# Weight-block prefetch policy, deferred conv-gate tail in the FFN, and wider use of the reduced-product projection in mixer A

A Trainium2 kernel in Tile, reviewed for correctness before it was run.

## The reference

~~~python
import math
import jax
import jax.numpy as jnp
from jax import lax
import numpy as np
D_MODEL = 2048
BATCH = 1
SEQ = 256
DEPTH = 2
N_MIXERS = 2
N_A_LAYERS = (DEPTH + 1) // 2
N_B_LAYERS = DEPTH // 2
EPS = 1e-6
NEG = -1e30
A_HEAD_DIM = 128
A_HEADS_PER_GROUP = 4
A_PATTERNS = ((128, 1), (512, 4), (2048, 16))
A_N_GROUPS = len(A_PATTERNS)
A_HEADS = A_HEADS_PER_GROUP * A_N_GROUPS
A_QKV_W = A_HEADS * A_HEAD_DIM
A_OUT_W = A_HEADS_PER_GROUP * A_HEAD_DIM
QBLK = 128
CHUNK = 128
B_GROUPS = 12
B_GROUP_W = 128
B_W = B_GROUPS * B_GROUP_W
MEM_LEN = 256
MEM_HEADS = 4
MEM_HEAD_DIM = 128
MEM_W = MEM_HEADS * MEM_HEAD_DIM
A_IN = 3 * A_QKV_W + MEM_W
A_OUT_IN = A_OUT_W + MEM_W
B_IN = 2 * B_W + MEM_W
B_OUT_IN = B_W + MEM_W
FF = 5632
CONV_W = 3
kernel_name = "hybrid_dilated_sgu_memory_encoder"
def rmsnorm(x, g):
    xf = x.astype(jnp.float32)
    y = xf * lax.rsqrt(jnp.mean(xf * xf, axis=-1, keepdims=True) + EPS)
    return (y * g.astype(jnp.float32)).astype(x.dtype)
def alibi_slopes():
    return (2.0 ** (-8.0 * (np.arange(A_HEADS) + 1) / A_HEADS)).astype(np.float32)
def dilated_window_attention(q, k, v, dilation, n_side, slopes):
    B, S, H, E = q.shape
    L = S // dilation
    nblk = -(-L // QBLK)
    Lp = nblk * QBLK
    W = QBLK + 2 * n_side
    qs = q.reshape(B, L, dilation, H, E)
    ks = k.reshape(B, L, dilation, H, E)
    vs = v.reshape(B, L, dilation, H, E)
    qb = jnp.pad(qs, ((0, 0), (0, Lp - L), (0, 0), (0, 0), (0, 0)))
    qb = qb.reshape(B, nblk, QBLK, dilation, H, E)
    pad_k = ((0, 0), (n_side, n_side + Lp - L), (0, 0), (0, 0), (0, 0))
    kp = jnp.pad(ks, pad_k)
    vp = jnp.pad(vs, pad_k)
    idx = np.arange(nblk)[:, None] * QBLK + np.arange(W)[None, :]
    kb = kp[:, idx]
    vb = vp[:, idx]
    s = jnp.einsum('bnqrhe,bnkrhe->bnrhqk', qb.astype(jnp.float32),
                   kb.astype(jnp.float32)) * (E ** -0.5)
    rel = np.arange(W)[None, :] - n_side - np.arange(QBLK)[:, None]
    band = np.abs(rel) <= n_side
    jk = np.arange(nblk)[:, None] * QBLK - n_side + np.arange(W)[None, :]
    valid = (jk >= 0) & (jk < L)
    mask = band[None, :, :] & valid[:, None, :]
    dist = (np.abs(rel) * dilation).astype(np.float32)
    alibi = -slopes[:, None, None] * dist[None]
    s = s + alibi[None, None, None]
    s = jnp.where(mask[None, :, None, None], s, NEG)
    lse = jax.nn.logsumexp(s, axis=-1)
    p = jnp.exp(s - lse[..., None])
    o = jnp.einsum('bnrhqk,bnkrhe->bnqrhe', p, vb.astype(jnp.float32))
    o = o.reshape(B, Lp, dilation, H, E)[:, :L].reshape(B, S, H, E)
    lse = lse.transpose(0, 1, 4, 2, 3).reshape(B, Lp, dilation, H)[:, :L].reshape(B, S, H)
    return o, lse
def mixer_a(proj):
    B, S, _ = proj.shape
    qkv = proj.reshape(B, S, 3, A_N_GROUPS, A_HEADS_PER_GROUP, A_HEAD_DIM)
    slopes_all = jnp.asarray(alibi_slopes())
    outs, lses = [], []
    for g, (window, dilation) in enumerate(A_PATTERNS):
        n_side = (window // 2) // dilation
        sl = slopes_all[g * A_HEADS_PER_GROUP:(g + 1) * A_HEADS_PER_GROUP]
        o, l = dilated_window_attention(qkv[:, :, 0, g], qkv[:, :, 1, g],
                                        qkv[:, :, 2, g], dilation, n_side, sl)
        outs.append(o)
        lses.append(l)
    outs = jnp.stack(outs)
    wts = jax.nn.softmax(jnp.stack(lses), axis=0)
    comb = jnp.sum(wts[..., None] * outs, axis=0)
    return comb.reshape(B, S, A_OUT_W).astype(proj.dtype)
def mixer_b(proj_uv, v_norm_g, w_s, s_bias):
    B, S, _ = proj_uv.shape
    uv = jax.nn.gelu(proj_uv, approximate=False)
    u, v = uv[..., :B_W], uv[..., B_W:]
    v = rmsnorm(v, v_norm_g)
    vc = v.reshape(B, S // CHUNK, CHUNK, B_GROUPS, B_GROUP_W)
    mixed = jnp.einsum('gpq,bcqge->bcpge', w_s, vc) + s_bias.T[None, None, :, :, None]
    return u * mixed.reshape(B, S, B_W)
def memory_cross_attention(qm, mem_n, w_kv):
    B, S, _ = qm.shape
    M = mem_n.shape[1]
    kv = jnp.einsum('bmd,df->bmf', mem_n, w_kv).reshape(B, M, 2, MEM_HEADS, MEM_HEAD_DIM)
    q = qm.reshape(B, S, MEM_HEADS, MEM_HEAD_DIM).astype(jnp.float32)
    k = kv[:, :, 0].astype(jnp.float32)
    v = kv[:, :, 1].astype(jnp.float32)
    s = jnp.einsum('bshe,bmhe->bhsm', q, k) * (MEM_HEAD_DIM ** -0.5)
    p = jax.nn.softmax(s, axis=-1)
    o = jnp.einsum('bhsm,bmhe->bshe', p, v)
    return o.reshape(B, S, MEM_W).astype(qm.dtype)
def conv_ffn(h, w_up, conv_w, conv_b, w_down):
    a = jnp.einsum('bsd,df->bsf', h, w_up)
    ap = jnp.pad(a, ((0, 0), (1, 1), (0, 0)))
    a = ap[:, :-2] * conv_w[0] + ap[:, 1:-1] * conv_w[1] + ap[:, 2:] * conv_w[2] + conv_b
    gate, val = a[..., :FF], a[..., FF:]
    return jnp.einsum('bsf,fd->bsd', jax.nn.gelu(gate, approximate=False) * val, w_down)
def setup_inputs(seed: int = 0) -> dict:
    key = jax.random.key(seed)
    ks = jax.random.split(key, 20)
    def nrm(k, shape, scale):
        return jax.random.normal(k, shape, jnp.float32) * scale
    D = D_MODEL
    return {
        "x": nrm(ks[0], (BATCH, SEQ, D), 1.0),
        "mem": nrm(ks[1], (BATCH, MEM_LEN, D), 1.0),
        "mix_norm_g": 1.0 + nrm(ks[2], (DEPTH, D), 0.02),
        "ffn_norm_g": 1.0 + nrm(ks[3], (DEPTH, D), 0.02),
        "mem_norm_g": 1.0 + nrm(ks[4], (DEPTH, D), 0.02),
        "w_mem_kv": nrm(ks[5], (DEPTH, D, 2 * MEM_W), D ** -0.5),
        "a_w_in": nrm(ks[6], (N_A_LAYERS, D, A_IN), D ** -0.5),
        "a_w_out": nrm(ks[7], (N_A_LAYERS, A_OUT_IN, D), A_OUT_IN ** -0.5),
        "b_w_in": nrm(ks[8], (N_B_LAYERS, D, B_IN), D ** -0.5),
        "b_v_norm_g": 1.0 + nrm(ks[9], (N_B_LAYERS, B_W), 0.02),
        "b_w_s": nrm(ks[10], (N_B_LAYERS, B_GROUPS, CHUNK, CHUNK), CHUNK ** -0.5),
        "b_s_bias": 1.0 + nrm(ks[11], (N_B_LAYERS, B_GROUPS, CHUNK), 0.02),
        "b_w_out": nrm(ks[12], (N_B_LAYERS, B_OUT_IN, D), B_OUT_IN ** -0.5),
        "ffn_w_up": nrm(ks[13], (DEPTH, D, 2 * FF), D ** -0.5),
        "ffn_conv_w": nrm(ks[14], (DEPTH, CONV_W, 2 * FF), CONV_W ** -0.5),
        "ffn_conv_b": nrm(ks[15], (DEPTH, 2 * FF), 0.02),
        "ffn_w_down": nrm(ks[16], (DEPTH, FF, D), FF ** -0.5),
        "final_norm_g": 1.0 + nrm(ks[17], (D,), 0.02),
    }
def reference(x, mem, mix_norm_g, ffn_norm_g, mem_norm_g, w_mem_kv, a_w_in, a_w_out,
              b_w_in, b_v_norm_g, b_w_s, b_s_bias, b_w_out, ffn_w_up, ffn_conv_w,
              ffn_conv_b, ffn_w_down, final_norm_g):
    for i in range(DEPTH):
        h = rmsnorm(x, mix_norm_g[i])
        mem_n = rmsnorm(mem, mem_norm_g[i])
        j = i // N_MIXERS
        if i % N_MIXERS == 0:
            proj = jnp.einsum('bsd,df->bsf', h, a_w_in[j])
            tok = mixer_a(proj[..., :3 * A_QKV_W])
            mem_out = memory_cross_attention(proj[..., 3 * A_QKV_W:], mem_n, w_mem_kv[i])
            w_out = a_w_out[j]
        else:
            proj = jnp.einsum('bsd,df->bsf', h, b_w_in[j])
            tok = mixer_b(proj[..., :2 * B_W], b_v_norm_g[j], b_w_s[j], b_s_bias[j])
            mem_out = memory_cross_attention(proj[..., 2 * B_W:], mem_n, w_mem_kv[i])
            w_out = b_w_out[j]
        cat = jnp.concatenate([tok, mem_out], axis=-1)
        x = x + jnp.einsum('bsf,fd->bsd', cat, w_out)
        h = rmsnorm(x, ffn_norm_g[i])
        x = x + conv_ffn(h, ffn_w_up[i], ffn_conv_w[i], ffn_conv_b[i], ffn_w_down[i])
    return rmsnorm(x, final_norm_g)
_drawn_inputs = setup_inputs
def setup_inputs(seed=0):
    import zlib
    import numpy as np
    out = dict(_drawn_inputs(seed))
    spreads = {}
    factors = {'mix_norm_g': 3.373,
     'mem_norm_g': 8.0,
     'b_v_norm_g': 27.246,
     'b_s_bias': 29.713,
     'final_norm_g': 7.958,
     'ffn_norm_g': 8.0,
     'ffn_conv_b': 8.0}
    for name, (base, spread) in spreads.items():
        noise = np.random.default_rng([zlib.crc32(name.encode()), seed]).standard_normal(out[name].shape)
        drawn = base * np.exp(spread * noise) if base else spread * noise
        out[name] = jnp.asarray(drawn.astype(out[name].dtype))
    for name, factor in factors.items():
        out[name] = (out[name] * factor).astype(out[name].dtype)
    return out
~~~

## The kernel before

This version passed the check below.

~~~python
from contextlib import ExitStack
from functools import partial
import concourse.bass as bass
import concourse.tile as tile
from concourse import mybir
from concourse._compat import with_exitstack
from concourse.masks import make_identity
F16 = mybir.dt.float16
F32 = mybir.dt.float32
I32 = mybir.dt.int32
AF = mybir.ActivationFunctionType
ALU = mybir.AluOpType
AX = mybir.AxisListType
P = 128
T = 256
D = 2048
KD = D // P
FF = 5632
FT = FF // P
KC = 4
KB = 8
FG = 512
PW = 2 * P
EPS = 1e-6
NEG = -1e30
NH = 4
NG = 3
BG = 12
E_SCALE = 128 ** -0.5
SLOPES = [2.0 ** (-8.0 * (i + 1) / 12) for i in range(12)]
DILATION = (1, 4, 16)
SIDE = (64, 64, 64)
SW = 64.0
S_CAT = (1.0, 0.25)
S_ACT = 0.125
S_QKV = 16.0
S_P = 16384.0
PIECES, FINE = 1, 4
CX = 4096.0
UP_FORM = (False, True)
IN_FORM = (False, True)
DOWN_K = 32
WARM = (36, 32, 36, 24)
AHEAD = 1
C_MEM, C_MIX, C_FFN, C_FIN, C_BV, C_CW, C_CB = 0, 32, 64, 96, 112, 124, 124 + 528
C_ALL = C_CB + 176
@with_exitstack
def trunk(ctx: ExitStack, tc: tile.TileContext, xT, memT, par, w, wsT, sbias, out):
    nc = tc.nc
    V, S, PE = nc.vector, nc.scalar, nc.tensor
    pool = ctx.enter_context(tc.tile_pool(name="pool", bufs=1))
    wraw = ctx.enter_context(tc.tile_pool(name="wraw", bufs=3))
    wsp = ctx.enter_context(tc.tile_pool(name="wsp", bufs=3))
    wsum = ctx.enter_context(tc.tile_pool(name="wsum", bufs=2))
    tmp = ctx.enter_context(tc.tile_pool(name="tmp", bufs=2))
    acc = ctx.enter_context(tc.tile_pool(name="acc", bufs=3, space=bass.MemoryType.PSUM))
    accb = ctx.enter_context(tc.tile_pool(name="accb", bufs=2, space=bass.MemoryType.PSUM))
    misc = ctx.enter_context(tc.tile_pool(name="misc", bufs=3, space=bass.MemoryType.PSUM))
    x = pool.tile([P, KD, T], F32, name="x")
    xs = pool.tile([P, KD, 2 * T], F16, name="xs")
    xu = pool.tile([P, KD, 2 * T], F16, name="xu")
    prm = pool.tile([P, C_ALL], F32, name="prm")
    ident = pool.tile([P, P], F32, name="ident")
    ident16 = pool.tile([P, P], F16, name="ident16")
    ones = pool.tile([P, P], F32, name="ones")
    busy = pool.tile([P, P], F16, name="busy")
    rm = pool.tile([P, 2], F32, name="rm")
    rmb = pool.tile([P, T], F32, name="rmb")
    km = pool.tile([P, NH, 2 * T], F16, name="km")
    own = {}
    pending = []
    fine = [0]
    def step():
        if pending:
            pending.pop(0)()
    rings = {"raw": [wraw] * 3, "whi": [wsp] * 3}
    more, turns = {}, {"raw": 0, "whi": 0}
    def next_of(name, dtype, ffn=False):
        r = more.get(name, rings[name]) if ffn else rings[name]
        turns[name] = (turns[name] + 1) % len(r)
        return r[turns[name]].tile([P, KC * FG], dtype, name=name)
    plan, ready = [], {}
    def block(*key):
        if key in ready:
            parts = ready.pop(key)
        else:
            assert not plan or plan.pop(0) == key
            parts = (block_t if len(key) == 5 else block_n)(*key)
        while plan and len(ready) < AHEAD:
            k = plan.pop(0)
            ready[k] = (block_t if len(k) == 5 else block_n)(*k)
        step()
        return parts
    def blocks_of(nk, kb):
        return [(k0, min(kb, nk - k0)) for k0 in range(0, nk, kb)]
    def planned(name, pairs, nk, form=lambda g: 0, kb=KB):
        plan.extend((name, g, k0, kc, k0 < form(g)) for g in pairs for k0, kc in blocks_of(nk, kb))
    def planned_n(name, groups):
        plan.extend((name, g, c) for g in groups for c in range(KD // KC))
    def block_n(name, g, c, loads=1, beside=None):
        pieces = FINE if fine[0] > 0 else PIECES
        fine[0] -= 1
        raw = next_of("raw", F32)
        hi = next_of("whi", F16)
        lo = wsp.tile([P, KC * FG], F16, name="wlo")
        src = w[name][g, c].rearrange("p k f -> p (k f)")
        for n in range(loads):
            if beside is not None:
                beside(n)
            f = slice(n * KC * FG // loads, (n + 1) * KC * FG // loads)
            nc.sync.dma_start(out=raw[:, f], in_=src[:, f])
        for n in range(pieces):
            f = slice(n * KC * FG // pieces, (n + 1) * KC * FG // pieces)
            S.activation(hi[:, f], raw[:, f], AF.Copy, scale=SW)
            V.scalar_tensor_tensor(lo[:, f], raw[:, f], SW, hi[:, f], op0=ALU.mult, op1=ALU.subtract)
        return hi.rearrange("p (k f) -> p k f", k=KC), lo.rearrange("p (k f) -> p k f", k=KC)
    def block_t(name, g, k0, kc, form):
        ffn = name[:2] in ("up", "do")
        pieces = max(1, FINE * kc // KB) if fine[0] > 0 else PIECES
        fine[0] -= 1
        raw = next_of("raw", F32, ffn)
        hi = next_of("whi", F16, ffn)
        lo = wsp.tile([P, KC * FG], F16, name="wlo")
        n = 2 * kc * P
        src = w[name][g, k0 * P * PW:(k0 + kc) * P * PW].rearrange("(p x) -> p x", p=P)
        rows = [z[:, :n].rearrange("p (j f) -> p j f", j=2) for z in (raw, hi, lo)]
        nc.sync.dma_start(out=raw[:, :n], in_=src)
        tiles = [z[:, :n].rearrange("p (j k f) -> p j k f", j=2, k=kc) for z in (hi, lo)]
        if not form:
            for i in range(pieces):
                f = slice(i * kc * P // pieces, (i + 1) * kc * P // pieces)
                r, h, l = (z[:, :, f] for z in rows)
                S.activation(h, r, AF.Copy, scale=SW)
                V.scalar_tensor_tensor(l, r, SW, h, op0=ALU.mult, op1=ALU.subtract)
            return tiles
        r, h, l = rows
        s2 = wsum.tile([P, KB * P], F16, name="ws2")
        s41 = wsum.tile([P, KC * FG], F16, name="ws41")
        S.activation(hi[:, :n], raw[:, :n], AF.Copy, scale=SW)
        S.activation(raw[:, :n], raw[:, :n], AF.Copy, scale=SW * CX)
        V.scalar_tensor_tensor(l[:, 0, :], h[:, 0, :], -CX, r[:, 0, :], op0=ALU.mult, op1=ALU.add)
        V.scalar_tensor_tensor(l[:, 1, :], h[:, 1, :], -1.0 - CX, r[:, 1, :], op0=ALU.mult, op1=ALU.add)
        V.tensor_tensor(s2[:, :n // 2], l[:, 1, :], l[:, 0, :], op=ALU.subtract)
        V.tensor_tensor(s41[:, :n].rearrange("p (j f) -> p j f", j=2), h,
                        s2[:, :n // 2].unsqueeze(1).to_broadcast([P, 2, n // 2]), op=ALU.add)
        return tiles + [s2[:, :n // 2].rearrange("p (k f) -> p k f", k=kc),
                        s41[:, :n].rearrange("p (j k f) -> p j k f", j=2, k=kc)]
    def project_t(name, g, act, nk, evac, sums=None, form=0, before=None, kb=KB):
        a = acc.tile([P, FG], F32, name="acc")
        b = accb.tile([P, FG], F32, name="accb") if form else None
        done = [0, 0]
        blocks = blocks_of(nk, kb)
        last = [blocks[-1][0] + blocks[-1][1], min(form, nk)]
        def mm(bank, at, n, weights, moving, stop=False):
            PE.matmul((a, b)[bank][:, at:at + n], weights, moving, start=done[bank] == 0, stop=stop)
            done[bank] = 1
        for c, (k0, kc) in enumerate(blocks):
            if before is not None:
                before(c)
            parts = block(name, g, k0, kc, k0 < form)
            hi, lo = parts[:2]
            end = k0 + kc == nk
            if k0 < form:
                s2, s41 = parts[2:]
                for k in range(kc):
                    mm(0, 0, T, hi[:, 0, k, :], act(k0 + k)[:, :T])
                    mm(0, 0, P, hi[:, 0, k, :], act(k0 + k)[:, T:T + P])
                step()
                for k in range(kc):
                    mm(0, T, T, hi[:, 1, k, :], act(k0 + k)[:, :T])
                    mm(0, T, P, hi[:, 1, k, :], sums(k0 + k)[:, 3 * P:])
                stop = k0 + kc == last[1]
                for k in range(kc):
                    mm(1, 0, P, lo[:, 0, k, :], act(k0 + k)[:, :P])
                for k in range(kc):
                    mm(1, P, P, lo[:, 1, k, :], sums(k0 + k)[:, 2 * P:3 * P])
                for k in range(kc):
                    mm(1, 3 * P, P, s2[:, k, :], sums(k0 + k)[:, P:2 * P])
                for k in range(kc):
                    mm(1, 2 * P, P, s41[:, 1, k, :], sums(k0 + k)[:, :P], stop=stop and k == kc - 1)
                for k in range(kc):
                    mm(0, P, P, s41[:, 0, k, :], act(k0 + k)[:, T + P:], stop=end and k == kc - 1)
                continue
            for j in range(2):
                if j == 1:
                    step()
                for k in range(kc):
                    mm(0, j * T, T, hi[:, j, k, :], act(k0 + k)[:, :T])
                    mm(0, j * T, T, hi[:, j, k, :], act(k0 + k)[:, T:])
                for k in range(kc):
                    mm(0, j * T, T, lo[:, j, k, :], act(k0 + k)[:, :T], stop=end and j == 1 and k == kc - 1)
        if not form:
            evac(g, a.rearrange("p (j t) -> p j t", j=2))
            return
        r = tmp.tile([P, FG], F32, name="wr", bufs=1)
        v = tmp.tile([P, P], F32, name="wv", bufs=1)
        S.activation(r[:, :P], b[:, :P], AF.Copy)
        V.tensor_tensor(v, b[:, 3 * P:], r[:, :P], op=ALU.add)
        V.tensor_tensor(r[:, P:3 * P].rearrange("p (a t) -> p a t", a=2), b[:, P:3 * P].rearrange("p (a t) -> p a t", a=2),
                        v.unsqueeze(1).to_broadcast([P, 2, P]), op=ALU.add)
        V.tensor_tensor(r[:, 3 * P:], b[:, 2 * P:3 * P], r[:, P:2 * P], op=ALU.add)
        V.scalar_tensor_tensor(r, r, 1.0 / CX, a, op0=ALU.mult, op1=ALU.add)
        evac(g, r.rearrange("p (j t) -> p j t", j=2))
    def form_sums(d, a):
        a1, a2, l1, l2 = (a[:, :, i * P:(i + 1) * P] for i in range(4))
        s1, s2, s3, s4 = (d[:, :, i * P:(i + 1) * P] for i in range(4))
        V.scalar_tensor_tensor(s1, l2, CX, a2, op0=ALU.mult, op1=ALU.add)
        V.tensor_tensor(s2, a1, s1, op=ALU.subtract)
        V.tensor_tensor(s3, a2, a1, op=ALU.subtract)
        V.scalar_tensor_tensor(s4, s2, 1.0 / CX, l1, op0=ALU.mult, op1=ALU.add)
    def project_n(name, g, act, nk, evac, before=None, loads=1, beside=None):
        ps = [acc.tile([P, FG], F32, name="acc") for _ in range(2)]
        for c in range(nk // KC):
            if before is not None:
                before(c)
            if c == 0 and beside is not None:
                hi, lo = block_n(name, g, c, loads, beside)
            else:
                hi, lo = block(name, g, c)
            for t in range(2):
                if t == 1:
                    step()
                for k in range(KC):
                    kk = c * KC + k
                    ah = act[:, kk, t * P:(t + 1) * P]
                    al = act[:, kk, T + t * P:T + (t + 1) * P]
                    PE.matmul(ps[t], ah, hi[:, k, :], start=(kk == 0), stop=False)
                    PE.matmul(ps[t], ah, lo[:, k, :], start=False, stop=False)
                    PE.matmul(ps[t], al, hi[:, k, :], start=False, stop=(kk == nk - 1))
        for t in range(2):
            evac(t, ps[t])
    def split(dst, src, scale):
        S.activation(dst[:, :, :T], src, AF.Copy, scale=scale)
        V.scalar_tensor_tensor(dst[:, :, T:2 * T], src, scale, dst[:, :, :T], op0=ALU.mult, op1=ALU.subtract)
    def split_n(hi, lo, src, scale):
        S.activation(hi, src, AF.Copy, scale=scale)
        V.scalar_tensor_tensor(lo, src, scale, hi, op0=ALU.mult, op1=ALU.subtract)
    def split_pair(dst, src):
        split_n(dst[:, :, :T], dst[:, :, T:], src, S_QKV / SW)
    def rsqrt(dst, mean, n):
        s = tmp.tile([P, n], F32, name=f"rq_s{n}", bufs=1)
        q = tmp.tile([P, n], F32, name=f"rq_q{n}", bufs=1)
        S.activation(s, mean, AF.Sqrt)
        V.reciprocal(dst, s)
        V.tensor_tensor(q, dst, dst, op=ALU.mult)
        V.scalar_tensor_tensor(q, q, -0.5, mean, op0=ALU.mult, op1=ALU.mult)
        V.scalar_tensor_tensor(dst, q, 1.5, dst, op0=ALU.add, op1=ALU.mult)
    def keep_clock(n):
        ps = misc.tile([P, FG], F32, name="misc")
        for _ in range(n):
            PE.matmul(ps[:, :P], busy, busy, start=True, stop=True)
    class Squares:
        def add(self, g, src):
            if g == 0:
                self.sum2 = tmp.tile([P, 2, T], F32, name="part", bufs=1)
                S.activation(self.sum2, src, AF.Square)
            else:
                sq = tmp.tile([P, 2, T], F32, name="sq", bufs=1)
                S.activation(sq, src, AF.Square)
                if g == KD // 2 - 1:
                    self.part, self.last = self.sum2[:, 0, :], [self.sum2[:, 1, :], sq[:, 0, :], sq[:, 1, :]]
                else:
                    V.tensor_tensor(self.sum2, self.sum2, sq, op=ALU.add)
            if g == 2:
                S.activation(tmp.tile([P, 1], F32, name="warm"), self.sum2[:, 0, :1], AF.Sqrt)
        def add_chunk(self, c, src, mp):
            if c == 0:
                self.sum4 = mp.tile([P, KC, T], F32, name="sum4", bufs=2)
                S.activation(self.sum4, src, AF.Square)
                return
            sq = mp.tile([P, KC, T], F32, name="sq4")
            S.activation(sq, src, AF.Square)
            V.tensor_tensor(self.sum4, self.sum4, sq, op=ALU.add)
            if c == KD // KC - 1:
                V.tensor_tensor(self.sum4[:, :2, :], self.sum4[:, :2, :], self.sum4[:, 2:, :], op=ALU.add)
                self.part, self.last = self.sum4[:, 0, :], [self.sum4[:, 1, :]]
        def rstd(self, r_tok, idle=False):
            if idle:
                keep_clock(WARM[1])
            ps = misc.tile([P, FG], F32, name="misc")
            parts = [self.part] + self.last
            for i, sq in enumerate(parts):
                for t in range(2):
                    PE.matmul(ps[:, t:t + 1], sq[:, t * P:(t + 1) * P], ones[:, :1], start=(i == t == 0), stop=(i == len(parts) - 1 and t == 1))
            if idle:
                keep_clock(WARM[2])
            mean = tmp.tile([P, 2], F32, name="mean")
            V.tensor_scalar(mean, ps[:, :2], 1.0 / D, EPS, op0=ALU.mult, op1=ALU.add)
            rsqrt(r_tok, mean, 2)
    def over_partitions(r_tok):
        dg = tmp.tile([P, 2, P], F32, name="dg", bufs=1)
        V.tensor_scalar(dg[:, 0, :], ident, r_tok[:, 0:1], None, op0=ALU.mult)
        S.activation(dg[:, 1, :], ident, AF.Copy, scale=r_tok[:, 1:2])
        ps = misc.tile([P, FG], F32, name="misc")
        PE.matmul(ps[:, :T], ones, dg.rearrange("p a t -> p (a t)"), start=True, stop=True)
        return ps[:, :T]
    def norm_split(dst, src, col, squares, halves=False, idle=False):
        r_tok = tmp.tile([P, 2], F32, name="r_tok")
        squares.rstd(r_tok, idle)
        r = over_partitions(r_tok)
        if idle:
            keep_clock(WARM[3])
        for k in range(KD):
            h = tmp.tile([P, T], F32, name="h")
            o, i, s = h, src[:, k, :], r
            if halves:
                o = h.rearrange("p (a t) -> p a t", a=2)
                i, s = (z.rearrange("p (t a) -> p a t", a=2) for z in (i, s))
            V.scalar_tensor_tensor(o, i, prm[:, col + k:col + k + 1], s, op0=ALU.mult, op1=ALU.mult)
            split(dst[:, k:k + 1, :], h.unsqueeze(1), 1.0)
    xg = xu.rearrange("p k t -> p (k t)").bitcast(F32).rearrange("p (k t) -> p k t", t=T)
    def norm_ready(squares, idle=False):
        r_tok = tmp.tile([P, 2], F32, name="r_tok")
        squares.rstd(r_tok, idle)
        r = over_partitions(r_tok)
        if idle:
            keep_clock(WARM[3])
        k = 0
        for n in (1, 1, 2, 4, 4, 4):
            h = xg[:, k:k + n, :]
            V.tensor_tensor(h, h, r.unsqueeze(1).to_broadcast([P, n, T]), op=ALU.mult)
            split(xs[:, k:k + n, :], h, 1.0)
            k += n
    def sums_later():
        for k in range(0, KD, KC):
            pending.append(lambda: None)
            pending.append(lambda k=k: form_sums(xu[:, k:k + KC, :], xs[:, k:k + KC, :]))
    def k_out(g, src):
        a = tmp.tile([P, 2, T], F32, name="ja", bufs=1)
        V.tensor_tensor(a, src, rmb.unsqueeze(1).to_broadcast([P, 2, T]), op=ALU.mult)
        split_n(km[:, 2 * g:2 * g + 2, :T], km[:, 2 * g:2 * g + 2, T:], a, 1.0)
    def v_out(t, ps):
        split_n(own["v"][:, t, 0, :], own["v"][:, t, 1, :], ps, rm[:, t:t + 1])
    def own_tiles(p, rows=None):
        own["v"] = p.tile([P, 2, 2, FG], F16, name="vm")
        own["q"] = p.tile([P, NH, 2 * T], F16, name="qm")
        own["m"] = p.tile([P, KD, 2 * T], F16, name="ms") if rows is None else rows
    at = []
    def products(out, pairs):
        pairs = [(a[i], b[j]) for a, b in pairs for i, j in ((0, 0), (0, 1), (1, 0))]
        for n, (a, b) in enumerate(pairs):
            PE.matmul(out, a, b, start=(n == 0), stop=(n == len(pairs) - 1))
    def softmax(dst, s, scale, n):
        m = tmp.tile([P, n], F32, name=f"sm_m{n}")
        l = tmp.tile([P, n], F32, name=f"sm_l{n}")
        r = tmp.tile([P, n], F32, name=f"sm_r{n}")
        e = s
        if n > 1:
            e = at[-1].tile([P, FG], F32, name="s").rearrange("p (n f) -> p n f", n=n)
        V.tensor_reduce(m, s, axis=AX.X, op=ALU.max)
        V.tensor_scalar(m, m, -scale, None, op0=ALU.mult)
        for i in range(n):
            S.activation(e[:, i, :], s[:, i, :], AF.Exp, bias=m[:, i:i + 1], scale=scale, accum_out=l[:, i:i + 1])
        V.tensor_scalar(l, l, 1.0 / S_P, None, op0=ALU.mult)
        V.reciprocal(r, l)
        for i in range(n):
            split_n(dst[:, 0, i, :], dst[:, 1, i, :], e[:, i, :], r[:, i:i + 1])
    def transposed(blocks):
        pT = at[-1].tile([P, 8, P], F16, name="pT")
        ps = misc.tile([P, FG], F32, name="misc").bitcast(F16).rearrange("p (b t) -> p b t", b=8)
        for b in range(8):
            PE.transpose(ps[:, b, :], blocks[b], ident16)
        S.activation(pT, ps, AF.Copy)
        return pT
    def mem_attention(cat, k0, scale):
        pf, pT = {}, {}
        qm, vm = own["q"], own["v"]
        def scores(h):
            ps = misc.tile([P, FG], F32, name="misc")
            for t in range(2):
                q = [qm[:, h, i * T + t * P:i * T + (t + 1) * P] for i in range(2)]
                k = [km[:, h, i * T:(i + 1) * T] for i in range(2)]
                products(ps[:, t * T:(t + 1) * T], [(q, k)])
            pf[h] = at[-1].tile([P, 2, 2, T], F16, name="pf")
            softmax(pf[h], ps.rearrange("p (t s) -> p t s", t=2), E_SCALE / (S_QKV * S_QKV), 2)
        def turn(h):
            pT[h] = transposed([pf[h][:, i, t, m * P:(m + 1) * P] for i in range(2) for m in range(2) for t in range(2)])
        def values(h):
            po = misc.tile([P, FG], F32, name="misc")
            products(po[:, :T], [([vm[:, m, i, h * P:(h + 1) * P] for i in range(2)],
                                  [pT[h][:, i * 4 + m * 2:i * 4 + m * 2 + 2, :].rearrange("p a t -> p (a t)")
                                   for i in range(2)]) for m in range(2)])
            split(cat[:, k0 + h:k0 + h + 1, :], po[:, :T].unsqueeze(1), scale / (S_QKV * S_P))
        s, t, v = ([partial(f, h) for h in range(NH)] for f in (scores, turn, values))
        return [s[0], s[1], t[0], s[2], v[0], t[1], s[3], v[1], t[2], v[2], t[3], v[3]]
    def residual(name, act, nk, scale, squares, halves=False, last=False, sums=None, form=lambda g: 0, gain=None):
        def add_out(g, src):
            xx = x[:, 2 * g:2 * g + 2, :]
            if halves:
                for j in range(2):
                    o = xx[:, j, :].rearrange("p (t a) -> p a t", a=2)
                    V.scalar_tensor_tensor(o, src[:, j, :].rearrange("p (a t) -> p a t", a=2), scale, o, op0=ALU.mult, op1=ALU.add)
            else:
                V.scalar_tensor_tensor(xx, src, scale, xx, op0=ALU.mult, op1=ALU.add)
            squares.add(g, xx)
            for j in range(2 if gain is not None else 0):
                k = 2 * g + j
                S.activation(xg[:, k, :], x[:, k, :], AF.Copy, scale=prm[:, gain + k:gain + k + 1])
            if last:
                for j in range(2):
                    k = 2 * g + j
                    S.activation(x[:, k, :], x[:, k, :], AF.Copy, scale=prm[:, C_FIN + k:C_FIN + k + 1])
        for g in range(KD // 2):
            project_t(name, g, act, nk, add_out, sums, form(g))
    xact, xsum = lambda k: xs[:, k, :], lambda k: xu[:, k, :]
    def ffn(i, squares):
        with tc.tile_pool(name=f"ffw{i}", bufs=1) as fw, tc.tile_pool(name=f"ffr{i}", bufs=2) as fwr, \
                tc.tile_pool(name=f"ffn{i}", bufs=1) as fp, tc.tile_pool(name=f"fft{i}", bufs=2) as ft:
            sums_later()
            more.update(raw=rings["raw"] + [fwr, fwr], whi=rings["whi"] + [fw])
            act = fp.tile([P, FT, 2 * T], F16, name="act")
            gate = {}
            for g in range(FT):
                half = g % 2
                o = gate[half] = ft.tile([P, 2, T], F32, name=f"conv{half}", bufs=2 - half)
                before, after = (ft.tile([P, 2, T], F32, name=f"tap{z}", bufs=1) for z in (0, 2))
                def conv(g, src, half=half, o=o, before=before, after=after):
                    for j in range(2):
                        f = half * FT + g - half + j
                        cw = C_CW + i * 264 + f
                        tap = [prm[:, cw + z * 88:cw + z * 88 + 1] for z in range(3)]
                        cb = prm[:, C_CB + i * 88 + f:C_CB + i * 88 + f + 1]
                        S.activation(o[:, j, :], src[:, j, :], AF.Identity, bias=cb, scale=tap[1])
                        S.activation(before[:, j, :], src[:, j, :], AF.Copy, scale=tap[0])
                        S.activation(after[:, j, :], src[:, j, :], AF.Copy, scale=tap[2])
                    V.tensor_tensor(o[:, :, 1:], o[:, :, 1:], before[:, :, :T - 1], op=ALU.add)
                    V.tensor_tensor(o[:, :, :T - 1], o[:, :, :T - 1], after[:, :, 1:], op=ALU.add)
                    if half == 0:
                        S.activation(o, o, AF.Gelu)
                    else:
                        V.tensor_tensor(gate[0], gate[0], o, op=ALU.mult)
                        split(act[:, g - 1:g + 1, :], gate[0], S_ACT)
                project_t(f"up{i}", g, xact, KD, conv, xsum, up_form(g))
            room = lambda k, n=KC: (xs, xu)[k // KD][:, k % KD:k % KD + n, :]
            for k in range(0, DOWN_K, KC):
                pending.append(lambda k=k: form_sums(room(k), act[:, k:k + KC, :]))
            residual(f"down{i}", lambda k: act[:, k, :], FT, 1.0 / (SW * S_ACT), squares, last=i == 1,
                     sums=lambda k: room(k, 1)[:, 0, :], form=down_form)
            more.clear()
    def mixer_a(later):
        with tc.tile_pool(name="ma", bufs=1) as mp, tc.tile_pool(name="mat", bufs=2) as mt:
            at.append(mt)
            cat = mp.tile([P, 2 * NH, 2 * T], F16, name="cat")
            v = mp.tile([P, 2, 2, NH * NG * P], F16, name="v")
            dist = mp.tile([P, 3, P], F32, name="dist")
            near = mp.tile([P, 3, P], F32, name="near")
            comb = mp.tile([P, 2, P], F32, name="comb")
            def masks():
                di = mt.tile([P, FG], F32, name="s").bitcast(I32)[:, :3 * P].rearrange("p (a t) -> p a t", a=3)
                dj = mt.tile([P, FG], F32, name="s").bitcast(I32)[:, :P]
                nc.gpsimd.iota(di, pattern=[[-1, 3], [-2, P]], base=T + 1, channel_multiplier=2)
                V.tensor_copy(dist, di)
                V.tensor_scalar(dist, dist, float(-T), None, op0=ALU.add)
                S.activation(dist, dist, AF.Abs)
                V.tensor_scalar(near, dist, float(SIDE[0]), NEG, op0=ALU.is_gt, op1=ALU.mult)
                for g in (1, 2):
                    V.tensor_scalar(dj, di[:, 1, :], DILATION[g] - 1, None, op0=ALU.bitwise_and)
                    V.tensor_scalar(comb[:, g - 1, :], dj, 0.0, NEG, op0=ALU.is_gt, op1=ALU.mult)
            def v_out(g):
                def f(t, ps):
                    c = slice(g * FG, (g + 1) * FG)
                    split_n(v[:, t, 0, c], v[:, t, 1, c], ps, S_QKV / SW)
                return f
            pending.extend(mem_attention(cat, 0, S_CAT[0]) + [masks] + later)
            sums_later()
            assert len(pending) <= 24
            for g in range(3):
                project_n("ainv", g, xs, KD, v_out(g))
            qk, bias = {}, {}
            def qk_out(g, src):
                h, r = divmod(2 * (g - 2), 2 * NG)
                if r == 0:
                    qk[h] = mt.tile([P, 2 * NG, 2 * T], F16, name="qk")
                split_pair(qk[h][:, r:r + 2, :], src)
            cols = (((1, 0), (2, 0), (0, 0), (0, 1)), ((0, 0), (0, 1), (1, 1), (2, 1)))
            pf, pT, po = {}, {}, {}
            def scores(h, t):
                if t == 0:
                    bias[h] = mt.tile([P, 6, P], F32, name="bias", bufs=1)
                    for o, d, z, g in ((slice(0, 2), slice(0, 2), near[:, 0:2, :], 0),
                                       (slice(2, 3), slice(1, 2), comb[:, 0:1, :], 1),
                                       (slice(3, 4), slice(1, 2), comb[:, 1:2, :], 2),
                                       (slice(4, 6), slice(1, 3), near[:, 1:3, :], 0)):
                        V.scalar_tensor_tensor(bias[h][:, o, :], dist[:, d, :], -SLOPES[g * NH + h], z,
                                               op0=ALU.mult, op1=ALU.add)
                ps = misc.tile([P, FG], F32, name="misc")
                b = 0
                while b < 4:
                    g, a = cols[t][b]
                    n = 2 if g == 0 else 1
                    q = [qk[h][:, g, i * T + t * P:i * T + (t + 1) * P] for i in range(2)]
                    k = [qk[h][:, NG + g, i * T + a * P:i * T + (a + n) * P] for i in range(2)]
                    products(ps[:, b * P:(b + n) * P], [(q, k)])
                    b += n
                s = mt.tile([P, FG], F32, name="s").unsqueeze(1)
                V.scalar_tensor_tensor(s[:, 0, :], ps, E_SCALE / (S_QKV * S_QKV),
                                       bias[h][:, 2 - 2 * t:6 - 2 * t, :].rearrange("p b t -> p (b t)"),
                                       op0=ALU.mult, op1=ALU.add)
                pf[h, t] = mt.tile([P, 2, 1, FG], F16, name="pf")
                softmax(pf[h, t], s, 1.0, 1)
            def turn(h, t):
                pT[h, t] = transposed([pf[h, t][:, i, 0, b * P:(b + 1) * P] for i in range(2) for b in range(4)])
            def values(h, t):
                if t == 0:
                    po[h] = misc.tile([P, FG], F32, name="misc")
                products(po[h][:, t * P:(t + 1) * P],
                         [([v[:, a, i, (h * NG + g) * P:(h * NG + g + 1) * P] for i in range(2)],
                           [pT[h, t][:, i * 4 + b, :] for i in range(2)]) for b, (g, a) in enumerate(cols[t])])
                if t == 1:
                    split(cat[:, NH + h:NH + h + 1, :], po[h][:, :T].unsqueeze(1), S_CAT[0] / (S_QKV * S_P))
            done = 0
            for g in range(2 * NH * NG // 2):
                project_t("ain", 2 + g, xact, KD, qk_out, xsum, in_form(2 + g))
                while done < NH and (done + 1) * 2 * NG <= (g + 1) * 2:
                    first, mid, end = ([partial(f, done, t) for t in range(2)] for f in (scores, turn, values))
                    wait = [] if done == NH - 1 else [lambda: None]
                    pending.extend(first[:1] + wait + first[1:] + wait + mid[:1] + wait + mid[1:] + end)
                    done += 1
            fine[0] = 8
            project_t("kvk", 0, mact, KD, k_out, kb=KC)
            squares = Squares()
            residual("aout", lambda k: cat[:, k, :], 2 * NH, 1.0 / (SW * S_CAT[0]), squares, halves=True, gain=C_FFN)
            return squares
    def mixer_b():
        with tc.tile_pool(name="mb", bufs=1) as mp:
            cat = mp.tile([P, BG + NH, 2 * T], F16, name="cat")
            cu = mp.tile([P, BG + NH, 2 * T], F16, name="cu")
            v = mp.tile([P, 2, BG * P], F32, name="v")
            vs = xu.rearrange("p k c -> p (k c)")[:, :4 * BG * P].rearrange("p (t i c) -> p t i c", t=2, i=2)
            ws = next_of("raw", F32)[:, :BG * P]
            wss = mp.tile([P, 2, BG * P], F16, name="wss")
            sb = mp.tile([P, BG, P], F32, name="sb")
            bv = mp.tile([P, BG], F32, name="bv")
            nc.sync.dma_start(out=ws, in_=wsT.rearrange("p g q -> p (g q)"))
            nc.sync.dma_start(out=sb, in_=sbias)
            split_n(wss[:, 0, :], wss[:, 1, :], ws, SW)
            V.tensor_scalar(bv, prm[:, C_BV:C_BV + BG], 1.0 / (SW * S_QKV), None, op0=ALU.mult)
            def v_out(g):
                def f(t, ps):
                    S.activation(v[:, t, g * FG:(g + 1) * FG], ps, AF.Gelu, scale=1.0 / SW)
                return f
            for g in range(2):
                project_t("bin", g, xact, KD, qm_out)
            with tc.tile_pool(name="mbm", bufs=2) as mm:
                at.append(mm)
                pending.extend(mem_attention(cat, BG, S_CAT[1]))
                for g in range(3):
                    project_n("binv", g, xs, KD, v_out(g))
            with tc.tile_pool(name="mbt", bufs=2) as mt:
                ss = mt.tile([P, 2], F32, name="ss")
                rs = mt.tile([P, 2], F32, name="rs")
                ws = next_of("raw", F32)[:, :BG * P]
                for t in range(2):
                    S.activation(ws, v[:, t, :], AF.Square, accum_out=ss[:, t:t + 1])
                V.tensor_scalar(ss, ss, 1.0 / (BG * P), EPS, op0=ALU.mult, op1=ALU.add)
                rsqrt(rs, ss, 2)
                V.tensor_scalar(rs, rs, S_QKV, None, op0=ALU.mult)
                for c in range(3):
                    for t in range(2):
                        f = slice(c * FG, (c + 1) * FG)
                        split_n(vs[:, t, 0, f], vs[:, t, 1, f], v[:, t, f], rs[:, t:t + 1])
                for g in range(BG // 2):
                    o = mt.tile([P, 2, T], F32, name="u")
                    def u_out(z, src, o=o, g=g):
                        S.activation(o, src, AF.Gelu, scale=1.0 / SW)
                        pm = misc.tile([P, FG], F32, name="misc")
                        for j in range(2):
                            ff = slice((2 * g + j) * P, (2 * g + j + 1) * P)
                            for c in range(2):
                                products(pm[:, j * T + c * P:j * T + (c + 1) * P], [([vs[:, c, i, ff] for i in range(2)], [wss[:, i, ff] for i in range(2)])])
                        mx = mt.tile([P, 2, T], F32, name="mx")
                        for j in range(2):
                            f = 2 * g + j
                            V.scalar_tensor_tensor(mx[:, j, :].rearrange("p (c t) -> p c t", c=2), pm[:, j * T:(j + 1) * T].rearrange("p (c t) -> p c t", c=2),
                                                   bv[:, f:f + 1],
                                                   sb[:, f:f + 1, :].to_broadcast([P, 2, P]), op0=ALU.mult, op1=ALU.add)
                        V.tensor_tensor(o, o, mx, op=ALU.mult)
                    project_t("bin", 2 + g, xact, KD, u_out)
                    split(cat[:, g * 2:(g + 1) * 2, :], o, S_CAT[1])
                squares = Squares()
                for k in range(0, BG + NH, KC):
                    pending.append(lambda k=k: form_sums(cu[:, k:k + KC, :], cat[:, k:k + KC, :]))
                residual("bout", lambda k: cat[:, k, :], BG + NH, 1.0 / (SW * S_CAT[1]), squares, gain=C_FFN + KD,
                         sums=lambda k: cu[:, k, :], form=bout_form)
                return squares
    up_form = lambda g: KD if g > 1 and UP_FORM[g % 2] else 0
    in_form = lambda g: KD if g > 1 and IN_FORM[g % 2] else 0
    bout_form = lambda g: BG + NH if g in (2, 4, 6) else 0
    down_form = lambda g: DOWN_K if g > 0 else 0
    V.memset(busy, 1.0)
    make_identity(nc, ident)
    V.tensor_copy(ident16, ident)
    V.memset(ones, 1.0)
    S.activation(tmp.tile([P, 1], F32, name="warm"), ones[:, :1], AF.Sqrt)
    keep_clock(WARM[0])
    mact = lambda k: own["m"][:, k, :]
    saved = tc.dram_tile([P, KD * 2 * T], F16, name="saved")
    def qm_out(g, src):
        split_pair(own["q"][:, 2 * g:2 * g + 2, :], src)
    def mem_again(c):
        again = next_of("raw", F32).rearrange("p (k t) -> p k t", k=KB)
        nc.sync.dma_start(out=again, in_=memT[:, c * KB:(c + 1) * KB, :])
        for n in range(KB):
            k = c * KB + n
            ms = own["m"]
            split_n(ms[:, k, :T], ms[:, k, T:], again[:, n, :], prm[:, C_MEM + KD + k:C_MEM + KD + k + 1])
        if c == 1:
            nc.gpsimd.dma_start(out=saved, in_=own["m"].rearrange("p k t -> p (k t)"))
    with tc.tile_pool(name="own0", bufs=1) as op:
        own_tiles(op)
        with tc.tile_pool(name="sums", bufs=1) as sums:
            mraw = sums.tile([P, KD, T], F32, name="mraw")
            nc.sync.dma_start(out=prm[:, :C_CW], in_=par[:, :C_CW])
            msq, xsq = Squares(), Squares()
            fine[0] = 12
            def mem_in(c, a, b):
                nc.sync.dma_start(out=mraw[:, a:b, :], in_=memT[:, a:b, :])
                for k in range(a, b):
                    split_n(own["m"][:, k, :T], own["m"][:, k, T:], mraw[:, k, :], prm[:, C_MEM + k:C_MEM + k + 1])
                if b % KC == 0:
                    msq.add_chunk(c, mraw[:, c * KC:b, :], sums)
            def x_in(c):
                nc.sync.dma_start(out=x[:, c * 4:(c + 1) * 4, :], in_=xT[:, c * 4:(c + 1) * 4, :])
                xsq.add_chunk(c, x[:, c * 4:(c + 1) * 4, :], sums)
                if c == 3:
                    norm_split(xs, x, C_MIX, xsq, halves=True)
            def mem_ahead(c):
                if c > 0:
                    mem_in(c, c * KC, (c + 1) * KC)
                if c == 3:
                    msq.rstd(rm)
                    V.tensor_scalar(rm, rm, S_QKV / SW, None, op0=ALU.mult)
                    S.activation(rmb, over_partitions(rm), AF.Copy)
            project_n("kv0v", 0, own["m"], KD, v_out, before=mem_ahead, loads=4, beside=lambda n: mem_in(0, n, n + 1))
            for g in range(2):
                project_t("kv0k", g, mact, KD, k_out, before=lambda c, g=g: x_in(2 * g + c))
            nc.sync.dma_start(out=prm[:, C_CW:], in_=par[:, C_CW:])
            planned("ain", range(2), KD)
            planned_n("ainv", range(3))
            planned("ain", range(2, 2 + NH * NG), KD, in_form)
            planned("kvk", range(1), KD, kb=KC)
            planned("aout", range(KD // 2), 2 * NH)
            planned("kvl", range(1), KD)
            planned("up0", range(FT), KD, up_form)
            planned("down0", range(KD // 2), FT, down_form)
            planned_n("kvv", range(1))
            planned("bin", range(2), KD)
            planned_n("binv", range(3))
            planned("bin", range(2, 8), KD)
            planned("bout", range(KD // 2), BG + NH, bout_form)
            planned("up1", range(FT), KD, up_form)
            planned("down1", range(KD // 2), FT, down_form)
            for g in range(2):
                project_t("ain", g, xact, KD, qm_out)
            V.tensor_scalar(prm[:, C_CW:C_CB], prm[:, C_CW:C_CB], 1.0 / SW, None, op0=ALU.mult)
        squares = mixer_a([partial(mem_again, c) for c in range(2)])
        fine[0] = 8
        norm_ready(squares)
        project_t("kvl", 0, mact, KD, lambda g, src: k_out(1, src))
    squares = Squares()
    ffn(0, squares)
    with tc.tile_pool(name="own1", bufs=1) as op:
        own_tiles(op, xu)
        nc.gpsimd.dma_start(out=xu.rearrange("p k t -> p (k t)"), in_=saved)
        fine[0] = 8
        norm_split(xs, x, C_MIX + KD, squares)
        project_n("kvv", 0, own["m"], KD, v_out)
        squares = mixer_b()
    fine[0] = 8
    norm_ready(squares, idle=True)
    squares = Squares()
    ffn(1, squares)
    r_tok = tmp.tile([P, 2], F32, name="r_tok")
    squares.rstd(r_tok, True)
    r = over_partitions(r_tok)
    k = 0
    for n in (1, 3, 4, 4, 4):
        V.tensor_tensor(x[:, k:k + n, :], x[:, k:k + n, :], r.unsqueeze(1).to_broadcast([P, n, T]), op=ALU.mult)
        nc.sync.dma_start(out=out[:, k:k + n, :], in_=x[:, k:k + n, :])
        k += n
def kernel(**inputs):
    import numpy as np
    import concourse.bacc as bacc
    from concourse.bass_utils import run_bass_kernel_spmd as run
    a = {k: np.asarray(v) for k, v in inputs.items()}
    def blocks(m, kc=KC):
        k, f = m.shape
        fw = KC * FG // kc
        return np.ascontiguousarray(m.reshape(k // (kc * P), kc, P, f // fw, fw).transpose(3, 0, 2, 1, 4))
    def cols(v):
        return v.reshape(-1, P).T
    def rows_t(m):
        return np.ascontiguousarray(m.T.reshape(KD, P, T).transpose(1, 0, 2))
    def take(m, parts):
        return np.concatenate([m[:, s:e] for s, e in parts], axis=1)
    def pairs(m, kb=KB):
        k, f = m.shape
        parts = []
        for k0 in range(0, k, kb * P):
            b = m[k0:k0 + kb * P].reshape(-1, P, f // PW, 2, P).transpose(2, 1, 3, 0, 4)
            parts.append(b.reshape(f // PW, -1))
        return np.ascontiguousarray(np.concatenate(parts, axis=1))
    win, bin_, kv = a["a_w_in"][0], a["b_w_in"][0], a["w_mem_kv"]
    hd = lambda which, g, h: (which * 1536 + (g * NH + h) * P, which * 1536 + (g * NH + h + 1) * P)
    order = [(4608, 5120)]
    for h in range(NH):
        order += [hd(0, g, h) for g in range(NG)] + [hd(1, g, h) for g in range(NG)]
    arrays = {"w_ain": pairs(take(win, order))}
    arrays["w_ainv"] = blocks(take(win, [hd(2, g, h) for h in range(NH) for g in range(NG)]))
    arrays["w_bin"] = pairs(take(bin_, [(3072, 3584), (0, 1536)]))
    arrays["w_binv"] = blocks(take(bin_, [(1536, 3072)]))
    arrays["w_aout"] = pairs(np.concatenate([a["a_w_out"][0][512:], a["a_w_out"][0][:512]]))
    arrays["w_bout"] = pairs(a["b_w_out"][0])
    arrays["w_kv0k"] = pairs(kv[0][:, :FG])
    arrays["w_kv0v"] = blocks(kv[0][:, FG:])
    arrays["w_kvk"] = pairs(kv[1][:, :PW], KC)
    arrays["w_kvl"] = pairs(kv[1][:, PW:FG])
    arrays["w_kvv"] = blocks(kv[1][:, FG:])
    up = [s for g in range(FF // PW) for s in ((g * PW, (g + 1) * PW), (FF + g * PW, FF + (g + 1) * PW))]
    for i in range(2):
        arrays[f"w_up{i}"] = pairs(take(a["ffn_w_up"][i], up))
        arrays[f"w_down{i}"] = pairs(a["ffn_w_down"][i])
    arrays["xT"] = rows_t(a["x"][0])
    arrays["memT"] = rows_t(a["mem"][0])
    par = [cols(a[n][i]) for n in ("mem_norm_g", "mix_norm_g", "ffn_norm_g") for i in range(2)]
    par += [cols(a["final_norm_g"]), cols(a["b_v_norm_g"][0])]
    par += [cols(a["ffn_conv_w"][i][q]) for i in range(2) for q in range(3)]
    par += [cols(a["ffn_conv_b"][i]) for i in range(2)]
    arrays["par"] = np.ascontiguousarray(np.concatenate(par, axis=1))
    arrays["wsT"] = np.ascontiguousarray(a["b_w_s"][0].transpose(2, 0, 1))
    arrays["sbias"] = np.ascontiguousarray(np.broadcast_to(a["b_s_bias"][0][None], (P, BG, P)))
    nc = bacc.Bacc("TRN2", target_bir_lowering=False, num_devices=1)
    ap = {n: nc.dram_tensor(n, v.shape, mybir.dt.from_np(v.dtype), kind="ExternalInput").ap()
          for n, v in arrays.items()}
    out = nc.dram_tensor("outT", (P, KD, T), F32, kind="ExternalOutput").ap()
    with tile.TileContext(nc) as tc:
        trunk(tc, ap["xT"], ap["memT"], ap["par"], {n[2:]: v for n, v in ap.items() if n.startswith("w_")},
              ap["wsT"], ap["sbias"], out)
    r = run(nc, [arrays], core_ids=[0])
    o = r.results[0]["outT"]
    return np.ascontiguousarray(o.transpose(1, 0, 2).reshape(D, T).T)[None]
~~~

## The change

The change rebalances engine work around the weight stream. In the FFN, weight blocks are now prepared when they are needed, and the vector and GELU tail of each conv group is queued to run after the next group's first block has been split, so that the tensor engine gets its weights sooner. Outside the FFN, and on entering or leaving one of its two projections, one block is still prepared ahead. Mixer A uses the reduced-product form for two of every three q/k groups instead of one of two, and one PSUM evacuation copy moves from ScalarE to VectorE.

~~~diff
--- before.py
+++ after.py
@@ -37,12 +37,11 @@
 S_P = 16384.0
 PIECES, FINE = 1, 4
 CX = 4096.0
 UP_FORM = (False, True)
-IN_FORM = (False, True)
+IN_FORM = (False, True, True)
 DOWN_K = 32
 WARM = (36, 32, 36, 24)
-AHEAD = 1
 C_MEM, C_MIX, C_FFN, C_FIN, C_BV, C_CW, C_CB = 0, 32, 64, 96, 112, 124, 124 + 528
 C_ALL = C_CB + 176
 @with_exitstack
 def trunk(ctx: ExitStack, tc: tile.TileContext, xT, memT, par, w, wsT, sbias, out):
@@ -79,15 +78,17 @@
         r = more.get(name, rings[name]) if ffn else rings[name]
         turns[name] = (turns[name] + 1) % len(r)
         return r[turns[name]].tile([P, KC * FG], dtype, name=name)
     plan, ready = [], {}
+    behind = []
+    in_ffn = lambda name: name[:2] in ("up", "do")
     def block(*key):
         if key in ready:
             parts = ready.pop(key)
         else:
             assert not plan or plan.pop(0) == key
             parts = (block_t if len(key) == 5 else block_n)(*key)
-        while plan and len(ready) < AHEAD:
+        if plan and not ready and not (key[0] == plan[0][0] and in_ffn(key[0])):
             k = plan.pop(0)
             ready[k] = (block_t if len(k) == 5 else block_n)(*k)
         step()
         return parts
@@ -114,9 +115,9 @@
             S.activation(hi[:, f], raw[:, f], AF.Copy, scale=SW)
             V.scalar_tensor_tensor(lo[:, f], raw[:, f], SW, hi[:, f], op0=ALU.mult, op1=ALU.subtract)
         return hi.rearrange("p (k f) -> p k f", k=KC), lo.rearrange("p (k f) -> p k f", k=KC)
     def block_t(name, g, k0, kc, form):
-        ffn = name[:2] in ("up", "do")
+        ffn = in_ffn(name)
         pieces = max(1, FINE * kc // KB) if fine[0] > 0 else PIECES
         fine[0] -= 1
         raw = next_of("raw", F32, ffn)
         hi = next_of("whi", F16, ffn)
@@ -157,8 +158,10 @@
         for c, (k0, kc) in enumerate(blocks):
             if before is not None:
                 before(c)
             parts = block(name, g, k0, kc, k0 < form)
+            while behind:
+                behind.pop()()
             hi, lo = parts[:2]
             end = k0 + kc == nk
             if k0 < form:
                 s2, s41 = parts[2:]
@@ -193,9 +196,9 @@
             evac(g, a.rearrange("p (j t) -> p j t", j=2))
             return
         r = tmp.tile([P, FG], F32, name="wr", bufs=1)
         v = tmp.tile([P, P], F32, name="wv", bufs=1)
-        S.activation(r[:, :P], b[:, :P], AF.Copy)
+        V.tensor_copy(r[:, :P], b[:, :P])
         V.tensor_tensor(v, b[:, 3 * P:], r[:, :P], op=ALU.add)
         V.tensor_tensor(r[:, P:3 * P].rearrange("p (a t) -> p a t", a=2), b[:, P:3 * P].rearrange("p (a t) -> p a t", a=2),
                         v.unsqueeze(1).to_broadcast([P, 2, P]), op=ALU.add)
         V.tensor_tensor(r[:, 3 * P:], b[:, 2 * P:3 * P], r[:, P:2 * P], op=ALU.add)
@@ -422,16 +425,19 @@
                         cb = prm[:, C_CB + i * 88 + f:C_CB + i * 88 + f + 1]
                         S.activation(o[:, j, :], src[:, j, :], AF.Identity, bias=cb, scale=tap[1])
                         S.activation(before[:, j, :], src[:, j, :], AF.Copy, scale=tap[0])
                         S.activation(after[:, j, :], src[:, j, :], AF.Copy, scale=tap[2])
-                    V.tensor_tensor(o[:, :, 1:], o[:, :, 1:], before[:, :, :T - 1], op=ALU.add)
-                    V.tensor_tensor(o[:, :, :T - 1], o[:, :, :T - 1], after[:, :, 1:], op=ALU.add)
-                    if half == 0:
-                        S.activation(o, o, AF.Gelu)
-                    else:
-                        V.tensor_tensor(gate[0], gate[0], o, op=ALU.mult)
-                        split(act[:, g - 1:g + 1, :], gate[0], S_ACT)
+                    def rest(g=g, half=half, o=o, before=before, after=after, first=gate[0]):
+                        V.tensor_tensor(o[:, :, 1:], o[:, :, 1:], before[:, :, :T - 1], op=ALU.add)
+                        V.tensor_tensor(o[:, :, :T - 1], o[:, :, :T - 1], after[:, :, 1:], op=ALU.add)
+                        if half == 0:
+                            S.activation(o, o, AF.Gelu)
+                        else:
+                            V.tensor_tensor(first, first, o, op=ALU.mult)
+                            split(act[:, g - 1:g + 1, :], first, S_ACT)
+                    behind.append(rest)
                 project_t(f"up{i}", g, xact, KD, conv, xsum, up_form(g))
+            behind.pop()()
             room = lambda k, n=KC: (xs, xu)[k // KD][:, k % KD:k % KD + n, :]
             for k in range(0, DOWN_K, KC):
                 pending.append(lambda k=k: form_sums(room(k), act[:, k:k + KC, :]))
             residual(f"down{i}", lambda k: act[:, k, :], FT, 1.0 / (SW * S_ACT), squares, last=i == 1,
@@ -583,9 +589,9 @@
                 residual("bout", lambda k: cat[:, k, :], BG + NH, 1.0 / (SW * S_CAT[1]), squares, gain=C_FFN + KD,
                          sums=lambda k: cu[:, k, :], form=bout_form)
                 return squares
     up_form = lambda g: KD if g > 1 and UP_FORM[g % 2] else 0
-    in_form = lambda g: KD if g > 1 and IN_FORM[g % 2] else 0
+    in_form = lambda g: KD if g > 1 and IN_FORM[g % 3] else 0
     bout_form = lambda g: BG + NH if g in (2, 4, 6) else 0
     down_form = lambda g: DOWN_K if g > 0 else 0
     V.memset(busy, 1.0)
     make_identity(nc, ident)
~~~

## The check

The check is the build for the chip, then a run in the instruction-level simulator with its race detector on. The run must end, and the outputs must be finite and agree with the reference within bounds. The ways it can end:

A. it passes
B. a data race: two accesses to the same memory (SBUF, PSUM or DRAM) that nothing orders, a PSUM bank conflict among them
C. a semaphore race: a wait that different increments can meet, or an increment or clear that is not ordered with a wait and can change what the wait sees
D. deadlock or hang: instructions wait on each other for ever, whether the build finds the cycle, the simulator stops, or the run times out
E. NaN or inf turns up in an output or on the way
F. wrong values: finite, but they differ from the reference by more than the check allows
G. a read of memory that was never written or still holds another tile's data, or an access out of bounds
H. the build refuses the kernel: no space, an operand or instruction that the hardware rules do not allow, or a check of the builder such as low-precision accumulation
I. the chip stops the program with an error

## The review, before the run

**Deferred tail (`behind`), the riskiest part.** `before` and `after` have `bufs=1`, and group g+1 calls `tile()` for them before `rest(g)` has run. A slot is taken at first write, and those writes are in `conv(g+1)`, the evacuation at the end of `project_t(g+1)`. `rest(g)` is traced earlier, after that call's first `block(...)`, by `while behind: behind.pop()()`. The old taps are therefore fully read before the new ones are first written, and Tile orders ScalarE's writes behind VectorE's reads.
- `conv1` has one buffer. It is written at odd g, and its last read is in `rest(g)`, before `conv(g+2)`. Safe.
- `conv0` has two buffers. It is written at even g and read in `rest(g)` and `rest(g+1)`. The second read comes at the start of group g+2, before `conv(g+2)`. Safe even with one buffer.
- Captures: `first=gate[0]` is bound when `conv` runs. At odd g that is the tile of g-1; at even g it is `o` itself, unused there. `g`, `half` and `o` are also bound as defaults.
- `rest` never touches `src`, so `wr` (`bufs=1`) and the `acc` bank are released by `conv` as before.
- Count: one append per group and one drain per next group. After g=43 exactly one is left, and `behind.pop()()` runs it before any `form_sums(room(k), act...)` is queued. All 44 `act` tiles are written before the down projection reads them.
- - No cycle: block g+1 needs only weight slots freed by matmuls or, for `raw`, by the splits of earlier blocks, and no matmul of group g+1 waits on `rest(g)`.

**Prefetch and plan.** `ready` holds at most one entry, always the next key.
- - Inside `up0`, nothing is prefetched, and each call after the first takes `plan.pop(0) == key`.
- At the last `up0` block, `plan[0][0]` is `down0`, so its first block is prepared and later found in `ready`. The same holds for kvl→up0, down0→kvv, bout→up1 and up1→down1.
- The kvv block prepared inside the FFN uses `next_of` without `ffn`, so it lies in pools that outlive the FFN.
- No other weight name begins with `up` or `do`. `step()` is still called once per `block`, so pacing is unchanged.

**Mixer A forms.** `IN_FORM[g % 3]` has three entries. Groups 2..13 now use the form for g%3 = 1 or 2: 8 groups instead of 6. `planned` and `project_t` use the same `in_form`, so the keys agree.

Group 2 is now the first form group, so `xu` must be complete earlier. Pending work is 12 + 1 + 2 + 8 = 23 items. The three `ainv` calls give 3 × 4 × 2 = 24 steps. The last `form_sums` pops at step 23, before `project_t("ain", 2)` is traced. Both paths of `project_t` step twice per block, so the attention work queued per head (at most 9 items, against 12 steps per head) still drains.

**PSUM.** Banks stay 3 + 2 + 3 = 8. `V.tensor_copy(r[:, :P], b[:, :P])` is an fp32 read of PSUM into SBUF. The following `tensor_tensor` has one PSUM input, within the limit in the Trainium skill's "PSUM — Partial Sum Buffer" page. The accumulation flags (`done[bank] == 0`, the `stop` conditions) are untouched.

**Space.** No tile is added or enlarged. `wr`, `wv`, `ws2`, `ws41` and `accb` existed already.

**Numerics.** The fp16 rounding of the sums enters after division by `CX` = 4096, about 2^-11 × 2^-12 relative. The activations are the ones that odd `ain` groups already used in this form, and the weights have the same scale. No new overflow range appears. The moved copy is exact in fp32.

**Least trusted place:** the single-buffered taps across the deferred tail. Trace order closes it. Second is the 23-of-24 step margin before group 2.

A 93%, B 1%, C 0.5%, D 1.5%, E 0.5%, F 2%, G 0.5%, H 0.5%, I 0.5%

Forecast: A

## The result

The version passed the check. It also gave the right result on a Trainium2 chip.

## An earlier try

An earlier version of this change read memory that it had not written, or went out of bounds:

~~~text
RuntimeError: Attempt to read data for sbuf tensor conv0_4988 (id: 415) accessed memory that's potentially conflicting with
  - qk_3439 (line 479, id: 307)
~~~

From that version to this one:

~~~diff
--- before.py
+++ after.py
@@ -426,14 +426,14 @@
                         S.activation(o[:, j, :], src[:, j, :], AF.Identity, bias=cb, scale=tap[1])
                         S.activation(before[:, j, :], src[:, j, :], AF.Copy, scale=tap[0])
                         S.activation(after[:, j, :], src[:, j, :], AF.Copy, scale=tap[2])
-                    def rest(g=g, half=half, o=o, before=before, after=after):
+                    def rest(g=g, half=half, o=o, before=before, after=after, first=gate[0]):
                         V.tensor_tensor(o[:, :, 1:], o[:, :, 1:], before[:, :, :T - 1], op=ALU.add)
                         V.tensor_tensor(o[:, :, :T - 1], o[:, :, :T - 1], after[:, :, 1:], op=ALU.add)
                         if half == 0:
                             S.activation(o, o, AF.Gelu)
                         else:
-                            V.tensor_tensor(gate[0], gate[0], o, op=ALU.mult)
-                            split(act[:, g - 1:g + 1, :], gate[0], S_ACT)
+                            V.tensor_tensor(first, first, o, op=ALU.mult)
+                            split(act[:, g - 1:g + 1, :], first, S_ACT)
                     behind.append(rest)
                 project_t(f"up{i}", g, xact, KD, conv, xsum, up_form(g))
             behind.pop()()
~~~

## Which parts matter

Each of these was run through the same check:

- the change without its part at lines 41 to 44 (from `IN_FORM = (False, True)`) of the kernel before: was refused by the build ("IndexError: tuple index out of range /   line 647, in trunk: planned("ain", range(2, 2 + NH * NG), KD, in_form) /   line 99, in planned: plan.extend((name, g, k0, kc, k0 < form(g)) for g in pairs for k0, kc in blocks_of(nk, kb))")

## Why

**Late binding in the deferred tail.** This is the place the earlier try decides. The loop runs `o = gate[half] = ft.tile([P, 2, T], F32, name=f"conv{half}", bufs=2 - half)` at the top of every group. The tail of group g is traced inside the next group's `project_t`, at `while behind:`. When the tail of g=1 runs, g=2 has already put a new `conv0` tile into `gate[0]`, and `conv(2)` has not yet written it.

The earlier try looked up `gate[0]` inside `rest`, so `V.tensor_tensor(gate[0], gate[0], o, op=ALU.mult)` read that unwritten tile. The tool's words fit: a read of a `conv0` tile in memory that still counts as a `qk` tile, which is a tile of mixer A. Every odd group but the last would take the wrong tile. At g=43 nothing rebinds `gate[0]` before the final `behind.pop()()`.

This version adds `first=gate[0]` to the arguments of `rest`. That default is evaluated when `conv` runs, at the end of the group's own `project_t`. At odd g it is then the tile of g-1, which `conv(g-1)` wrote and `rest(g-1)` has already passed through GELU. The diff between the two tries holds nothing else, so this binding is the repair.

**Single-buffered taps.** `before` and `after` have `bufs=1`. `rest(g)` reads them after the first `block(...)` of group g+1. Group g+1 writes its own taps only in its evacuation, after all its blocks. The old readers come first in the code, and Tile holds the new first write until the slot is free.

**Form of the q/k groups.** `IN_FORM[g % 3]` needs three entries. With the old pair restored, the first group of `range(2, 2 + NH * NG)` gives 2 % 3 = 2, and the build ends in `IndexError: tuple index out of range`. That run shows only that the new modulus needs the longer tuple.

Group 2 now uses the form, so `xu` must be filled one group earlier. The queue holds 12 + 1 + 2 + 8 = 23 items. Three `ainv` calls give 3 × 4 × 2 = 24 steps, so the last `form_sums` is traced before `project_t("ain", 2)`. Two more queued items would have failed `assert len(pending) <= 24` at the build. Even without that assert, the last `form_sums` would have been traced in group 2's first `block(...)`, ahead of its first use in group 2's second block. That case was not run.

**Prefetch.** `ready` holds at most one key, taken from the front of `plan` and the next to be asked for. Inside one FFN projection the new condition prepares nothing ahead, and `assert not plan or plan.pop(0) == key` checks the order at build time. At a change of projection one block is prepared and found again in `ready`.

**PSUM evacuation.** `V.tensor_copy(r[:, :P], b[:, :P])` reads fp32 from PSUM. The following add takes one input from PSUM and one from SBUF. The Trainium skill's page "PSUM — Partial Sum Buffer" says that a VectorE instruction given two PSUM tensor inputs reads the second as zeros, so this form of the add needs the copy, on VectorE or ScalarE.

**Not settled.** No error figure is shown, so the margin left by eight reduced-form groups instead of six is unknown. The new prefetch rule and the moved copy were not taken out alone. No timing is shown, so whether the change is faster is open.

## On a chip

The result states that this version also gave the right result on a Trainium2 chip, so the simulator pass is borne out there. How many runs that was, and after which earlier kernels on that core, is not shown. The Trainium skill's "PSUM — Partial Sum Buffer" page says that written-bits persist across kernels, and `project_t` answers this with `start=done[bank] == 0` on its first matmul into each of its banks.

## The review in hindsight

The forecast was right. The step that decided it was: "`first=gate[0]` is bound when `conv` runs. At odd g that is the tile of g-1". The earlier try shows that this binding separates the passing version from the failing one.

The ranking is open to question. The review named "the single-buffered taps across the deferred tail" as least trusted and gave the capture one bullet, without saying what a lookup made when the tail is traced would have read. The taps are guarded by Tile's slots, while a Python name resolved late is guarded by nothing when the tail is traced.

The count of 23 items against 24 steps is right, but the place was safer than its second rank suggests: `assert len(pending) <= 24` guards it at the build, and the last `form_sums` is first used in group 2's second block. The numerics paragraph reasons from bounds, and no shown figure confirms its margin.

## What to carry to other kernels

When work is moved into a closure that runs in a later loop trip, list every name it uses and ask which trip's value each holds when the closure runs. Bind tiles as default arguments, including those reached through a dictionary that the loop rebinds. When an index's modulus changes, check the table's length against every value the index takes. When a consumer moves earlier, recount the queued producers against the steps before it.
